# Start-up constant loads split into a small head and a later tail, with separate semaphores, a reordered constants layout and an early square-root on the Scalar engine

A Trainium2 kernel in raw Bass, reviewed for correctness before it was run.

## The reference

~~~python
import jax, jax.numpy as jnp
from jax import lax
import numpy as np
D_MODEL = 1024
BATCH = 1
SEQ = 512
DEPTH = 2
EPS = 1e-6
HEAD_DIM = 64
MIX_WIDTH = D_MODEL
N_GROUPS = 4
GROUP_WIDTH = MIX_WIDTH // N_GROUPS
POOL_WINDOWS = (2, 4, 8, 16)
POOL_GROUP = GROUP_WIDTH // len(POOL_WINDOWS)
SWA_Q_HEADS = GROUP_WIDTH // HEAD_DIM
SWA_KV_HEADS = 2
SWA_GQA = SWA_Q_HEADS // SWA_KV_HEADS
SWA_WINDOW = 128
SWA_BLOCK = SWA_WINDOW
CONV_WIDTH = 3
DIFF_HEADS = GROUP_WIDTH // HEAD_DIM
DIFF_QK_DIM = HEAD_DIM // 2
DIFF_V_DIM = HEAD_DIM
Q_BLOCK = 128
SPLITS = (GROUP_WIDTH,
          SWA_Q_HEADS * HEAD_DIM, SWA_KV_HEADS * HEAD_DIM, SWA_KV_HEADS * HEAD_DIM,
          GROUP_WIDTH, GROUP_WIDTH, GROUP_WIDTH,
          DIFF_HEADS * 2 * DIFF_QK_DIM, DIFF_HEADS * 2 * DIFF_QK_DIM, DIFF_HEADS * DIFF_V_DIM)
IN_PROJ_WIDTH = sum(SPLITS)
PEER_HEADS = 8
PEER_KEYS = 128
PEER_EXPERTS = PEER_KEYS * PEER_KEYS
PEER_QUERY_DIM = 256
PEER_HALF = PEER_QUERY_DIM // 2
PEER_TOPK = 16
PEER_TOKEN_BLOCK = 128
kernel_name = "hymba_pool_swa_conv_diff_peer"
def rms_norm(x, g):
    xf = x.astype(jnp.float32)
    y = xf * lax.rsqrt(jnp.mean(xf * xf, axis=-1, keepdims=True) + EPS)
    return (y * g.astype(jnp.float32)).astype(x.dtype)
def head_norm(y, g):
    b, s, w = y.shape
    nh = w // HEAD_DIM
    return rms_norm(y.reshape(b, s, nh, HEAD_DIM), g.reshape(nh, HEAD_DIM)).reshape(b, s, w)
def split_cols(z, sizes):
    out, off = [], 0
    for n in sizes:
        out.append(z[..., off:off + n])
        off += n
    return out
def alibi_slopes(n):
    return jnp.exp2(-8.0 * jnp.arange(1, n + 1, dtype=jnp.float32) / n)
def pool_mixer(p, w_pool):
    b, s, _ = p.shape
    pf = p.astype(jnp.float32).reshape(b, s, len(POOL_WINDOWS), POOL_GROUP)
    cs = jnp.cumsum(pf, axis=1)
    t = jnp.arange(s)
    pooled = []
    for gi, w in enumerate(POOL_WINDOWS):
        c = cs[:, :, gi]
        lagged = jnp.pad(c, ((0, 0), (w, 0), (0, 0)))[:, :s]
        cnt = jnp.minimum(t + 1, w).astype(jnp.float32)[None, :, None]
        pooled.append((c - lagged) / cnt)
    d = (jnp.stack(pooled, axis=2) - pf).astype(p.dtype)
    return jnp.einsum('bsgc,gcd->bsgd', d, w_pool).reshape(b, s, GROUP_WIDTH)
def swa_sink_attention(q, k, v, qn_g, kn_g, sinks, slopes):
    b, s, _ = q.shape
    nb = s // SWA_BLOCK
    q = rms_norm(q.reshape(b, s, SWA_KV_HEADS, SWA_GQA, HEAD_DIM), qn_g)
    k = rms_norm(k.reshape(b, s, SWA_KV_HEADS, HEAD_DIM), kn_g)
    v = v.reshape(b, s, SWA_KV_HEADS, HEAD_DIM)
    qb = q.reshape(b, nb, SWA_BLOCK, SWA_KV_HEADS, SWA_GQA, HEAD_DIM)
    def banded(a):
        ap = jnp.pad(a, ((0, 0), (SWA_BLOCK, 0), (0, 0), (0, 0)))
        blk = ap.reshape(b, nb + 1, SWA_BLOCK, SWA_KV_HEADS, HEAD_DIM)
        return jnp.concatenate([blk[:, :-1], blk[:, 1:]], axis=2)
    kb, vb = banded(k), banded(v)
    sc = jnp.einsum('bnqhgd,bnkhd->bhgnqk', qb, kb).astype(jnp.float32) * (HEAD_DIM ** -0.5)
    i = jnp.arange(SWA_BLOCK)[:, None]
    j = jnp.arange(2 * SWA_BLOCK)[None, :]
    dist = i + SWA_BLOCK - j
    kpos = jnp.arange(nb)[:, None, None] * SWA_BLOCK - SWA_BLOCK + j
    valid = (dist >= 0) & (dist < SWA_WINDOW) & (kpos >= 0)
    m_h = slopes.reshape(SWA_KV_HEADS, SWA_GQA)[None, :, :, None, None, None]
    sc = sc - m_h * dist.astype(jnp.float32)
    sc = jnp.where(valid[None, None, None], sc, -jnp.inf)
    sink = sinks.astype(jnp.float32).reshape(SWA_KV_HEADS, SWA_GQA)[None, :, :, None, None, None]
    mx = jnp.maximum(jnp.max(sc, axis=-1, keepdims=True), sink)
    e = jnp.exp(sc - mx)
    pr = e / (jnp.sum(e, axis=-1, keepdims=True) + jnp.exp(sink - mx))
    o = jnp.einsum('bhgnqk,bnkhd->bnqhgd', pr.astype(v.dtype), vb)
    return o.reshape(b, s, SWA_Q_HEADS * HEAD_DIM)
def short_conv_mixer(h, gate_b, gate_c, conv_w):
    z = gate_c * h
    y = lax.conv_general_dilated(z, conv_w[:, None, :].astype(z.dtype), window_strides=(1,),
                                 padding=[(CONV_WIDTH - 1, 0)],
                                 dimension_numbers=('NWC', 'WIO', 'NWC'),
                                 feature_group_count=GROUP_WIDTH)
    return gate_b * y
def diff_attention(q, k, v, qn_g, kn_g, lam, slopes):
    b, s, _ = q.shape
    nb = s // Q_BLOCK
    q = rms_norm(q.reshape(b, s, DIFF_HEADS, 2, DIFF_QK_DIM), qn_g)
    k = rms_norm(k.reshape(b, s, DIFF_HEADS, 2, DIFF_QK_DIM), kn_g)
    v = v.reshape(b, s, DIFF_HEADS, DIFF_V_DIM)
    qb = jnp.moveaxis(q.reshape(b, nb, Q_BLOCK, DIFF_HEADS, 2, DIFF_QK_DIM), 1, 0)
    kpos = jnp.arange(s)
    m_h = slopes[None, :, None, None, None]
    def block(args):
        qi, n = args
        qpos = n * Q_BLOCK + jnp.arange(Q_BLOCK)
        sc = jnp.einsum('bqhmd,bkhmd->bhmqk', qi, k).astype(jnp.float32) * (DIFF_QK_DIM ** -0.5)
        dist = qpos[:, None] - kpos[None, :]
        sc = sc - m_h * dist.astype(jnp.float32)
        sc = jnp.where(dist >= 0, sc, -jnp.inf)
        a = jax.nn.softmax(sc, axis=-1)
        w = a[:, :, 0] - lam * a[:, :, 1]
        return jnp.einsum('bhqk,bkhd->bqhd', w.astype(v.dtype), v)
    o = lax.map(block, (qb, jnp.arange(nb)))
    return jnp.moveaxis(o, 0, 1).reshape(b, s, DIFF_HEADS * DIFF_V_DIM)
def peer_ffn(xn, w_query, sub_keys, peer_u, peer_v):
    b, s, d = xn.shape
    t = b * s
    xt = xn.reshape(t, d)
    q = (xt @ w_query).reshape(t, PEER_HEADS, 2, PEER_HALF)
    sk = jnp.einsum('thcd,ckd->thck', q, sub_keys).astype(jnp.float32)
    top_s, top_i = lax.top_k(sk, PEER_TOPK)
    cand_s = top_s[:, :, 0, :, None] + top_s[:, :, 1, None, :]
    cand_i = top_i[:, :, 0, :, None] * PEER_KEYS + top_i[:, :, 1, None, :]
    cand_s = cand_s.reshape(t, PEER_HEADS, PEER_TOPK * PEER_TOPK)
    cand_i = cand_i.reshape(t, PEER_HEADS, PEER_TOPK * PEER_TOPK)
    best_s, best_pos = lax.top_k(cand_s, PEER_TOPK)
    idx = jnp.take_along_axis(cand_i, best_pos, axis=-1)
    gate = jax.nn.softmax(best_s, axis=-1)
    nblk = t // PEER_TOKEN_BLOCK
    def block(args):
        xb, ib, gb = args
        h = jnp.einsum('thkd,td->thk', peer_u[ib], xb).astype(jnp.float32)
        a = (gb * jax.nn.gelu(h, approximate=False)).astype(xb.dtype)
        return jnp.einsum('thk,thkd->td', a, peer_v[ib])
    out = lax.map(block, (xt.reshape(nblk, PEER_TOKEN_BLOCK, d),
                          idx.reshape(nblk, PEER_TOKEN_BLOCK, PEER_HEADS, PEER_TOPK),
                          gate.reshape(nblk, PEER_TOKEN_BLOCK, PEER_HEADS, PEER_TOPK)))
    return out.reshape(b, s, d).astype(xn.dtype)
def hybrid_layer(x, layer_idx, norm1_g, w_in, w_pool, swa_q_norm, swa_k_norm, swa_sinks, conv_w,
                 diff_q_norm, diff_k_norm, lam_q1, lam_k1, lam_q2, lam_k2, out_norm_g, w_out,
                 norm2_g, w_query, sub_keys, peer_u, peer_v):
    slopes = alibi_slopes(SWA_Q_HEADS + DIFF_HEADS)
    lam_init = 0.8 - 0.6 * float(np.exp(-0.3 * layer_idx))
    lam = (jnp.exp(jnp.sum(lam_q1.astype(jnp.float32) * lam_k1.astype(jnp.float32)))
           - jnp.exp(jnp.sum(lam_q2.astype(jnp.float32) * lam_k2.astype(jnp.float32))) + lam_init)
    xn = rms_norm(x, norm1_g)
    z = xn @ w_in
    p_a, q_b, k_b, v_b, h_c, b_c, c_c, q_d, k_d, v_d = split_cols(z, SPLITS)
    y_a = pool_mixer(p_a, w_pool)
    y_b = swa_sink_attention(q_b, k_b, v_b, swa_q_norm, swa_k_norm, swa_sinks, slopes[:SWA_Q_HEADS])
    y_c = short_conv_mixer(h_c, b_c, c_c, conv_w)
    y_d = diff_attention(q_d, k_d, v_d, diff_q_norm, diff_k_norm, lam, slopes[SWA_Q_HEADS:])
    g_a, g_b, g_c, g_d = split_cols(out_norm_g, (GROUP_WIDTH,) * N_GROUPS)
    y = jnp.concatenate([head_norm(y_a, g_a), head_norm(y_b, g_b), head_norm(y_c, g_c),
                         head_norm(y_d, g_d) * (1.0 - lam_init)], axis=-1)
    x = x + y @ w_out
    x = x + peer_ffn(rms_norm(x, norm2_g), w_query, sub_keys, peer_u, peer_v)
    return x
def setup_inputs(seed: int = 0) -> dict:
    key = jax.random.key(seed)
    ks = jax.random.split(key, 24)
    nrm = lambda k, shape, scale: jax.random.normal(k, shape, jnp.float32) * scale
    gain = lambda k, shape: 1.0 + 0.02 * jax.random.normal(k, shape, jnp.float32)
    L = DEPTH
    return {
        "x": nrm(ks[0], (BATCH, SEQ, D_MODEL), 1.0),
        "norm1_g": gain(ks[1], (L, D_MODEL)),
        "w_in": nrm(ks[2], (L, D_MODEL, IN_PROJ_WIDTH), D_MODEL ** -0.5),
        "w_pool": nrm(ks[3], (L, len(POOL_WINDOWS), POOL_GROUP, POOL_GROUP), POOL_GROUP ** -0.5),
        "swa_q_norm": gain(ks[4], (L, HEAD_DIM)),
        "swa_k_norm": gain(ks[5], (L, HEAD_DIM)),
        "swa_sinks": nrm(ks[6], (L, SWA_Q_HEADS), 1.0),
        "conv_w": nrm(ks[7], (L, CONV_WIDTH, GROUP_WIDTH), CONV_WIDTH ** -0.5),
        "diff_q_norm": gain(ks[8], (L, DIFF_QK_DIM)),
        "diff_k_norm": gain(ks[9], (L, DIFF_QK_DIM)),
        "lam_q1": nrm(ks[10], (L, DIFF_QK_DIM), 0.1),
        "lam_k1": nrm(ks[11], (L, DIFF_QK_DIM), 0.1),
        "lam_q2": nrm(ks[12], (L, DIFF_QK_DIM), 0.1),
        "lam_k2": nrm(ks[13], (L, DIFF_QK_DIM), 0.1),
        "out_norm_g": gain(ks[14], (L, MIX_WIDTH)),
        "w_out": nrm(ks[15], (L, MIX_WIDTH, D_MODEL), MIX_WIDTH ** -0.5),
        "norm2_g": gain(ks[16], (L, D_MODEL)),
        "w_query": nrm(ks[17], (L, D_MODEL, PEER_HEADS * PEER_QUERY_DIM), D_MODEL ** -0.5),
        "sub_keys": nrm(ks[18], (L, 2, PEER_KEYS, PEER_HALF), PEER_HALF ** -0.5),
        "peer_u": nrm(ks[19], (L, PEER_EXPERTS, D_MODEL), D_MODEL ** -0.5),
        "peer_v": nrm(ks[20], (L, PEER_EXPERTS, D_MODEL), PEER_HEADS ** -0.5),
    }
def reference(x, norm1_g, w_in, w_pool, swa_q_norm, swa_k_norm, swa_sinks, conv_w, diff_q_norm,
              diff_k_norm, lam_q1, lam_k1, lam_q2, lam_k2, out_norm_g, w_out, norm2_g, w_query,
              sub_keys, peer_u, peer_v):
    for l in range(DEPTH):
        x = hybrid_layer(x, l, norm1_g[l], w_in[l], w_pool[l], swa_q_norm[l], swa_k_norm[l],
                         swa_sinks[l], conv_w[l], diff_q_norm[l], diff_k_norm[l], lam_q1[l],
                         lam_k1[l], lam_q2[l], lam_k2[l], out_norm_g[l], w_out[l], norm2_g[l],
                         w_query[l], sub_keys[l], peer_u[l], peer_v[l])
    return x
_drawn_inputs = setup_inputs
def setup_inputs(seed=0):
    import zlib
    import numpy as np
    out = dict(_drawn_inputs(seed))
    spreads = {}
    factors = {'swa_q_norm': 2.946,
     'swa_k_norm': 2.768,
     'swa_sinks': 8.0,
     'diff_q_norm': 2.854,
     'diff_k_norm': 2.723}
    for name, (base, spread) in spreads.items():
        noise = np.random.default_rng([zlib.crc32(name.encode()), seed]).standard_normal(out[name].shape)
        drawn = base * np.exp(spread * noise) if base else spread * noise
        out[name] = __import__('jax').numpy.asarray(drawn.astype(out[name].dtype))
    for name, factor in factors.items():
        out[name] = (out[name] * factor).astype(out[name].dtype)
    return out
~~~

## The kernel before

This version passed the check below.

Parts that the change does not touch are left out, as marked.

~~~python
import math
from contextlib import ExitStack
from collections import namedtuple
from itertools import chain as chain_of
import numpy as np
import concourse.bass as bass
from concourse import mybir
DEPTH, SEQ, DM = 2, 512, 1024
P = 128
HALF = 256
TT = HALF // P
NBLK = 2 * DEPTH
KD = DM // P
EPS = 1e-6
PAD = 16
HEADS, TOPK, NKEYS = 8, 16, 128
CH = 4
CHUNKS = HEADS * TT * TOPK // CH
SLOTS = 10
NDIAG = 4
WS = 4
BIG = 3.0e38
MASK = -1.0e30
ZQB, ZKB, ZQD, ZKD = (0, 1), 2, (3, 4), (5, 6)
NORMED = 7
ZP, ZH, ZG, ZC = (7, 8), (9, 12), (10, 13), (11, 14)
NZ = 15
NV = 3
AHEAD = (4, 2)
Plan = namedtuple("Plan", "before z means conv pool squares sums")
FIRST = Plan((7, 8), {0: 9, 1: 10, 3: 11, 4: 12, 6: 13, 7: 14}, (1, 3), (4, 8), 5,
             {8: (0, 1, 2), 9: (3, 4, 5), 15: (6,), 16: (7,)}, 10)
LATER = Plan((), {a: 7 + a for a in range(8)}, (2, 4), (6, 8), 9,
             {9: (0, 1), 10: (2, 3), 11: (4, 5), 15: (6,), 16: (7,)}, 12)
YA = 6
EARLY_OUT = {13: (0, 1), 14: (2, 3), 15: (4, 5)}
EARLY_Q = 4
WBLOCKS = NZ + NV + 8 + 16
ITEMS = 16
YORDER = (4, 0, 1, 5, 2, 3, 6, 7)
SP_G1, SP_G2, SP_OG, SP_QKG, SP_CONV, SP_SINK, SP_LAM = 0, 8, 16, 24, 31, 37, 41
SP_N = SP_LAM + 128
CC_ID, CC_DB, CC_DD, CC_IOTA, CC_INVW, CC_CORR, CC_SLI, CC_EPS, CC_ID64 = (
    0, 128, 384, 896, 912, 914, 946, 950, 951)
QUAD = 64
GROUPS = 32
CC_S64 = CC_ID64 + QUAD
CC_S32 = CC_S64 + P + 30
CC_SPREAD = CC_S32 + P + 28
CC_N = CC_SPREAD + 4 * P
def norm_rows(n):
    n64 = n if n <= ZKB else n - NORMED
    return (2 * n64, 2) if n <= ZKB or n >= NORMED else (6 + 4 * (n - ZKB - 1), 4)
def spread_at(n):
    pair, i = (n // 2, n % 2) if n < NORMED else (4 + (n - NORMED) // 2, (n - NORMED) % 2)
    return slice(GROUPS * (pair % 4), GROUPS * (pair % 4 + 1)), CC_SPREAD + (2 * (pair // 4) + i) * P
def slope(h):
    return 2.0 ** -(h + 1)
def lam_init(layer):
    return 0.8 - 0.6 * float(np.exp(-0.3 * layer))
def layout_jobs(m):
    half, plan = m % 2, FIRST if m == 0 else LATER
    jobs = [(("xT", t, h), "dve", None) for t in range(TT) for h in range(2)]
    project = lambda i: (("z", i), "act", i if i < NORMED else NV + i)
    for i in range(NORMED + NV):
        jobs.append(project(i) if i < NORMED else (("v", i - NORMED), "act", i))
        if i == NORMED:
            jobs.append((("zs", 0), "act", None))
    jobs += [(("zb", j), "dve", None) for j in range(4)]
    scores = lambda a: [(("s", a, k), "dve", None) for k in range(1 if a < 8 else 2)]
    ahead = AHEAD[half]
    jobs += [project(i) for i in plan.before[:1]]
    for a in range(ahead):
        jobs += scores(a)
    jobs += [project(i) for i in plan.before[1:]]
    for a in range(ITEMS + 1):
        if a < ITEMS:
            jobs.append((("t", a), "act", None))
            if a + ahead < ITEMS:
                jobs += scores(a + ahead)
        if a:
            jobs.append((("o", a - 1), "act", None))
        if a in plan.z:
            jobs.append(project(plan.z[a]))
        if a == plan.pool:
# ... lines 86 to 106 left out
JOBS = [(m, name, by, w) for m in range(NBLK) for name, by, w in layout_jobs(m)]
JOB_AT = {(m, name): n for n, (m, name, _, _) in enumerate(JOBS)}
JOB_NTH = {}
for _m, _name, _by, _ in JOBS:
    JOB_NTH[_m, _name] = _by, 1 + sum(by == _by for by, _ in JOB_NTH.values())
WEIGHTS = [(m, name, w) for m, name, _, w in JOBS if w is not None]
W_AT = {(m, name): n for n, (m, name, _) in enumerate(WEIGHTS)}
W_FIRST = [next(n for n, (k, _, _) in enumerate(WEIGHTS) if k == m) for m in range(NBLK)]
BANKS = 6
# ... lines 116 to 119 left out
HEAD = 3 + NORMED + NV + 1 + ITEMS + 1 + 2 + 3
TAIL = [8, 8, 2] * (HEADS - EARLY_Q // 2) + [4] * EARLY_Q + [3] * 4
# ... lines 122 to 125 left out
def build(nc, x_d, wall_d, small_d, consts_d, g2b_d, late_d, uv_d, out_d):
    f32, u32 = mybir.dt.float32, mybir.dt.uint32
    ALU, ACT, AX = mybir.AluOpType, mybir.ActivationFunctionType, mybir.AxisListType.X
    ctx = ExitStack()
    with ctx:
        def sb(name, *shape, dt=f32):
            return ctx.enter_context(nc.sbuf_tensor(name, [P, *shape], dt))
        def sem(name):
            return ctx.enter_context(nc.semaphore(name))
# ... lines 135 to 150 left out
        w = sb("w", WS, KD, P)
        small = sb("small", DEPTH, SP_N)
        cc = sb("cc", CC_N)
        g2b = sb("g2b", DM)
        late = sb("late", 4, P)
        wpool, skt = late[:, 0:2, :], late[:, 2:4, :]
        sq_z = shared[:, 10 * HALF:(10 + NORMED) * HALF].rearrange("p (i t) -> p i t", t=HALF)
        sq_y = xnT
        sd = sb("sd", 2, HALF)
        pt_all = sb("pt", 1024)
        pt = [pt_all[:, :].rearrange("p (s k) -> p s k", s=n) for n in AHEAD]
        ss = sb("ss", 4)
        sdv = sb("sdv", 4)
        r1 = sb("r1", TT)
        r2 = sb("r2", SEQ // P)
        st = sb("st", AHEAD[0], 12)
        lam_t = sb("lam_t", DEPTH, 2, 32)
        lam_s = sb("lam_s", DEPTH, 2)
        lam_e = sb("lam_e", DEPTH, 2)
        neg_lam = sb("neg_lam", DEPTH)
        xc = sb("xc", DM)
        top_v = sb("top_v", 2, TOPK)
        top_i = sb("top_i", 2, TOPK, dt=u32)
        top_f = sb("top_f", 2, TOPK)
        scratch = sb("scratch", 768)
        hot = scratch[:, 0:512].rearrange("p (k a) -> p k a", a=TOPK)
        sc2 = scratch[:, 512:768].rearrange("p (c k) -> p c k", c=2)
        pool_sum = scratch[:, 0:2 * (PAD + HALF)].rearrange("p (i t) -> p i t", i=2)
        cand = sb("cand", TOPK, TOPK)
        cand2 = sb("cand2", TOPK, TOPK)
        best_v = sb("best_v", TOPK)
        best_p = sb("best_p", TOPK, dt=u32)
        pos_u = sb("pos_u", 2, TOPK, dt=u32)
        pos_f = sb("pos_f", 2, TOPK)
        ij = sb("ij", 2, TOPK)
        idx = sb("idx", 2, TOPK, dt=u32)
        neg_best = sb("neg_best", 1)
        gate_e = sb("gate_e", TOPK)
        gate_s = sb("gate_s", 2)
        gate = sb("gate", 2, TOPK)
        hdot = sb("hdot", 2, CH)
        gel = sb("gel", 2, CH)
        amp = sb("amp", 2, CH)
        diag = sb("diag", NDIAG, QUAD)
        bank = [ctx.enter_context(nc.psum_tensor(f"bank{i}", [P, 512], f32)) for i in range(BANKS)]
        ysum = ctx.enter_context(nc.psum_tensor("ysum", [P, DM], f32))
        s_const = sem("s_const")
        s_late = sem("s_late")
        s_wout = sem("s_wout")
        s_oy = sem("s_oy")
        s_oa = sem("s_oa")
        s_g2b = sem("s_g2b")
        s_xin = [sem(f"s_xin{t}") for t in range(TT)]
        s_xrest = sem("s_xrest")
        s_w = [sem(f"s_w{i}") for i in range(WS)]
        s_ready = sem("s_ready")
        s_done = {"act": sem("s_done_act"), "dve": sem("s_done_dve")}
        s_prep = sem("s_prep")
        s_lsum = sem("s_lsum")
        s_lexp = sem("s_lexp")
        s_sd = sem("s_sd")
        s_xn = sem("s_xn")
        s_sq = sem("s_sq")
        s_root = sem("s_root")
        s_pd = sem("s_pd")
        s_cv = sem("s_cv")
        s_nb = sem("s_nb")
        s_ex = sem("s_ex")
        s_pw = sem("s_pw")
        s_g = [sem(f"s_g{i}") for i in range(SLOTS)]
        s_idx = sem("s_idx")
        s_gm = sem("s_gm")
        s_ge = sem("s_ge")
        s_h = sem("s_h")
        s_hlast = sem("s_hlast")
        s_gl = sem("s_gl")
        s_gate = sem("s_gate")
        s_a = sem("s_a")
        s_dg = sem("s_dg")
        s_yc = sem("s_yc")
        s_x = sem("s_x")
        s_chain = sem("s_chain")
        s_out = sem("s_out")
        def ready(eng, m, name):
            eng.wait_ge(s_ready, JOB_AT[m, name] + 1)
        def done(eng, m, name):
            by, nth = JOB_NTH[m, name]
            eng.wait_ge(s_done[by], nth)
        def bank_of(m, name):
            return bank[JOB_AT[m, name] % BANKS]
        ident = cc[:, CC_ID:CC_ID + P]
        eps = cc[:, CC_EPS:CC_EPS + 1]
        ident64 = cc[:, CC_ID64:CC_ID64 + QUAD]
        CONSTS = 16 * 2
        def zcol(layer, first):
            return small[:, layer, first:first + 1]
        def z_home(i, half):
            c = half * HALF
            if i == ZKB:
                return kB[:, c:c + HALF]
            if i in ZKD:
                return kD[:, i - ZKD[0], c:c + HALF]
            if i in ZP:
                return pT[:, i - ZP[0], PAD + c:PAD + c + HALF]
            order = ZQB + ZQD + ZH + ZG + ZC
            return zt[:, order.index(i), :]
        def head_start(mixer, ran=0):
            for _ in range(HEAD - ran):
                next(mixer)
            return mixer
        WO = SLOTS - 4
        wout = gather[:, WO:SLOTS, :].rearrange("p s (i c k) -> p (s i) c k", i=2, c=KD)
        x2n = gather[:, WO - 1, 0:DM]
        def interleave(m, mixer, peer, first, slices_first=False):
            slices = work(m + 1) if m + 1 < NBLK else []
            rest = mixer(m + 1) if m + 1 < NBLK else iter(())
            if m == 0:
                slices = TAIL + slices
                rest = chain_of(first, rest)
            ran, spent, total = 0, 0, sum(slices)
            for c in range(CHUNKS):
                if not slices_first:
                    next(peer)
                while ran < len(slices) and spent * (CHUNKS - 2) < (c + 1) * total:
                    next(rest)
                    spent += slices[ran]
                    ran += 1
                if slices_first:
                    next(peer)
            for _ in peer:
                pass
            for _ in rest:
                pass
        block = ctx.enter_context(nc.Block())
        @block.sync
        def _(sp):
            x_t = x_d.rearrange("(t p) d -> p t d", p=P)
            sp.dma_start(x[:, 0, :], x_t[:, 0, :]).then_inc(s_xin[0], 16)
            sp.dma_start(small[:, :, :], small_d).then_inc(s_const, 16)
            sp.dma_start(cc[:, :], consts_d).then_inc(s_const, 16)
            sp.dma_start(x[:, 1, :], x_t[:, 1, :]).then_inc(s_xin[1], 16)
            def load_w(n):
                m, _, b = WEIGHTS[n]
                if n >= WS:
                    ready(sp, *WEIGHTS[n - WS][:2])
                sp.dma_start(w[:, n % WS, :, :], wall_d[m // 2, b]).then_inc(s_w[n % WS], 16)
            for n in range(WS):
                load_w(n)
            sp.dma_start(late[:, :, :], late_d[0]).then_inc(s_late, 16)
            sp.dma_start(g2b[:, :], g2b_d[0]).then_inc(s_g2b, 16)
            sp.dma_start(x[:, TT:, :], x_t[:, TT:, :]).then_inc(s_xrest, 16)
            for n in range(WS, len(WEIGHTS)):
                load_w(n)
                m = WEIGHTS[n][0]
                b = n - W_FIRST[m]
                if m == 0 and b in (8, 10, 12, 14):
                    i = b - 8
                    sp.dma_start(gather[:, WO + i // 2, :].rearrange("p (b c k) -> p b c k", b=2, c=KD),
                                 wall_d[0, NZ + NV + i:NZ + NV + i + 2].rearrange("b p c k -> p b c k")).then_inc(s_wout, 16)
                if m and m % 2 == 0 and b == WS:
                    ready(sp, m - 1, ("sk", 1, HEADS - 1))
                    sp.dma_start(late[:, :, :], late_d[m // 2]).then_inc(s_late, 16)
                if m and m % 2 == 0 and b == NZ + NV + 12:
                    sp.wait_ge(s_h, (m - 1) * CHUNKS + CHUNKS // 2 + 1)
                    sp.dma_start(g2b[:, :], g2b_d[m // 2]).then_inc(s_g2b, 16)
            first = SEQ // P * (DEPTH - 1)
            for t in range(SEQ // P):
                sp.wait_ge(s_x, first + t + 1)
                sp.dma_start(out_d[t * P:(t + 1) * P, :], x[:, t, :]).then_inc(s_out, 16)
            sp.wait_ge(s_out, 16 * (SEQ // P))
        @block.gpsimd
        def _(pool):
            for m in range(NBLK):
                for head in range(TT * HEADS):
                    g = m * TT * HEADS + head
                    pool.wait_ge(s_idx, g + 1)
                    for k in range(TOPK):
                        n = g * TOPK + k
                        if n >= SLOTS:
                            pool.wait_ge(s_yc, n - SLOTS + 1)
                        elif n == WO:
                            pool.wait_ge(s_oy, 4)
                        pool.indirect_dma_start(
                            gather[:, n % SLOTS, :], None, uv_d[m // 2],
                            bass.IndirectOffsetOnAxis(ap=idx[:, g % 2, k:k + 1], axis=0)
                        ).then_inc(s_g[n % SLOTS], 16)
        def mixer_pe(pe, m):
            layer, half = divmod(m, 2)
            t0 = half * TT
            plan = LATER if m else FIRST
# ... lines 341 to 353 left out
                    for k in range(4):
                        d = 4 * h + k
                        mm = nc.tensor.transpose(ps[:, k * P:(k + 1) * P], src[:, d * P:(d + 1) * P], ident)
                    mm.then_inc(s_ready, 1)
            def transposes(kind, which):
                yield
                for t in range(TT):
                    transpose_tile(kind, which, t, xn[:, t, :])
                    yield
            def project(name, tokens=slice(0, HALF)):
                wt = weights(name)
                ps = start(name)
                for d in range(KD):
                    mm = nc.tensor.matmul(ps[:, tokens], wt[:, d, :], xnT[:, d, tokens], start=d == 0, stop=d == KD - 1)
                mm.then_inc(s_ready, 1)
            def early_out(t, h, ns):
                for n in ns:
                    c = YORDER[n]
                    mm = nc.tensor.matmul(ysum[:, h * 512:(h + 1) * 512], yT[:, c, t * P:(t + 1) * P],
                                          wout[:, 4 * h:4 * h + 4, c, :], start=n == 0, stop=n == 7)
                if ns[-1] == 7:
                    mm.then_inc(s_oy, 1)
            def sum_squares(name, tiles):
                ps = start(name)
                for n in tiles:
                    pe.wait_ge(s_sq, 15 * m + n + 1)
                    row, groups = norm_rows(n)
                    first = CC_S64 + 30 - row if groups == 2 else CC_S32 + 28 - row
                    mm = nc.tensor.matmul(ps[:, 0:HALF], cc[:, first:first + P],
                                          sq_z[:, n, :] if n < NORMED else sq_y[:, n - NORMED, :],
                                          start=n == tiles[0], stop=n == tiles[-1])
                mm.then_inc(s_ready, 1)
            def spread(name, group, tiles):
                ps = start(name)
                pe.wait_ge(s_root, group)
                for i, n in enumerate(tiles):
                    rows, first = spread_at(n)
                    mm = nc.tensor.matmul(ps[:, i * HALF:(i + 1) * HALF], cc[rows, first:first + P],
                                          sd[rows, (group - 1) % 2, :], start=True, stop=True)
                mm.then_inc(s_ready, 1)
            if m == 0:
                pe.wait_ge(s_const, CONSTS)
            yield from transposes("xT", 0)
            done(pe, m, ("xT", TT - 1, 1))
            for i in range(NORMED + NV):
                if i < NORMED:
                    project(("z", i))
                else:
                    wt = weights(("v", i - NORMED))
                    ps = start(("v", i - NORMED))
                    for t in range(TT):
                        for d in range(KD):
                            mm = nc.tensor.matmul(ps[:, t * P:(t + 1) * P], xnT[:, d, t * P:(t + 1) * P], wt[:, d, :],
                                                  start=d == 0, stop=d == KD - 1)
                    mm.then_inc(s_ready, 1)
                if i == NORMED:
                    sum_squares(("zs", 0), range(NORMED))
                if i == NORMED + NV - 1:
                    for j in range(4):
                        spread(("zb", j), 3 * m + 1, range(2 * j, min(2 * j + 2, NORMED)))
                yield
            ahead = AHEAD[half]
            at, ptb = sc[half], pt[half]
            def attn_scores(a):
                swa, t, h, k0 = item(a, t0)
                tq, keys = (t - t0) * P, slice(k0 * P, (t + 1) * P)
                for mp in range(1 if swa else 2):
                    ps = start(("s", a, mp))
                    if swa:
                        rows = slice(64 * (h // 2), 64 * (h // 2) + 64)
                        q, k = zt[rows, h % 2, tq:tq + P], kB[rows, keys]
                    else:
                        row = 64 * (h % 2) + 32 * mp
                        rows = slice(row, row + 32)
                        q, k = zt[rows, 2 + h // 2, tq:tq + P], kD[rows, h // 2, keys]
                    nc.tensor.matmul(ps[:, 0:(t + 1 - k0) * P], q, k, start=True, stop=True).then_inc(s_ready, 1)
            for i in plan.before[:1]:
                project(("z", i))
            done(pe, m, ("zb", 3))
            for a in range(ahead):
                attn_scores(a)
            for i in plan.before[1:]:
                project(("z", i))
            yield
            for a in range(ITEMS + 1):
                if a < ITEMS:
                    swa, t, h, k0 = item(a, t0)
                    ps = start(("t", a))
                    pe.wait_ge(s_pw, ITEMS * m + a + 1)
                    for b in range(t + 1 - k0):
                        mm = nc.tensor.transpose(ps[:, b * P:(b + 1) * P], at[:, a % ahead, 0, b * P:(b + 1) * P], ident)
                    mm.then_inc(s_ready, 1)
                    if a + ahead < ITEMS:
                        attn_scores(a + ahead)
                if a:
                    swa, t, h, k0 = item(a - 1, t0)
                    ps = start(("o", a - 1))
                    done(pe, m, ("t", a - 1))
# ... lines 452 to 565 left out
                chunk_pe(pe, m * CHUNKS + c)
                yield
        @block.tensor
        def _(pe):
            first = head_start(mixer_pe(pe, 0))
            for _ in range(2):
                next(first)
            for m in range(NBLK):
                interleave(m, lambda n: mixer_pe(pe, n), peer_pe(pe, m), first, slices_first=True)
        def mixer_act(act, m):
            layer, half = divmod(m, 2)
            t0 = half * TT
            mean = 1.0 / DM
            plan = LATER if m else FIRST
            def x_rms_tile(which, t, spare):
                nc.scalar.activation(spare, x[:, t0 + t, :], ACT.Square, accum_out=ss[:, which + t:which + t + 1])\
                    .then_inc(s_actc, 1)
                actc[0] += 1
                act.wait_ge(s_actc, actc[0])
                nc.scalar.activation(sdv[:, which + t:which + t + 1], ss[:, which + t:which + t + 1], ACT.Sqrt,
                                     bias=eps, scale=mean).then_inc(s_sd, 1)
            def x_rms(which):
                for t in range(TT):
                    if m == 0 and which == 0:
                        act.wait_ge(s_xin[t], 16)
                    x_rms_tile(which, t, xn[:, t, :])
                for _ in range(TT + 1):
                    yield
            def square(n, dst, src):
                nc.scalar.activation(dst, src, ACT.Square).then_inc(s_sq, 1)
            def root(name, group):
                ready(act, m, name)
                if group >= 2:
                    pm, pg = divmod(group - 2, 3)
                    ready(act, pm, (("zb", 3), ("yb", 2), ("yb", 3))[pg])
                nc.scalar.activation(sd[:, group % 2, :], bank_of(m, name)[:, 0:HALF], ACT.Sqrt, bias=eps)\
                    .then_inc(s_done["act"], 1)
            def empty(name, out, in_):
                ready(act, m, name)
                nc.scalar.activation(out, in_, ACT.Copy).then_inc(s_done["act"], 1)
            if m == 0:
                act.wait_ge(s_const, CONSTS)
            elif m == 1:
                act.wait_ge(s_xrest, 16)
            elif layer:
                act.wait_ge(s_x, 2 * m - 2)
            if m:
                ready(act, m - 1, ("x2T", TT - 1, 1))
            yield from x_rms(0)
            for i in range(NORMED + NV):
                if i < NORMED:
                    empty(("z", i), z_home(i, half), bank_of(m, ("z", i))[:, 0:HALF])
                    done(act, m, ("z", i))
                    square(i, sq_z[:, i, :], z_home(i, half))
                else:
                    empty(("v", i - NORMED), vAll[:, t0:t0 + TT, (i - NORMED) * P:(i - NORMED + 1) * P],
                          bank_of(m, ("v", i - NORMED))[:, 0:HALF].rearrange("p (t c) -> p t c", t=TT))
                if i == NORMED:
                    root(("zs", 0), 3 * m)
                yield
            ahead = AHEAD[half]
            at, ptb = sc[half], pt[half]
            complete = {0: lambda: act.wait_ge(s_cv, 2 * m + 1), 1: lambda: done(act, m, ("pool", 1)),
                        3: lambda: act.wait_ge(s_cv, 2 * m + 2), 4: lambda: done(act, m, ("o", 7)),
                        6: lambda: done(act, m, ("o", 13)), 7: lambda: done(act, m, ("o", 15))}
            def square_y(n):
                if n in complete:
                    complete[n]()
                square(NORMED + n, sq_y[:, n, :], yT[:, YORDER[n], :])
            def attn_exp(a):
                swa, t, h, k0 = item(a, t0)
                s, cols = a % ahead, (t + 1 - k0) * P
                act.wait_ge(s_nb, ITEMS * m + a + 1)
                scale = (64 ** -0.5) * slope(h) if swa else (32 ** -0.5) * slope(4 + h)
                for mp in range(1 if swa else 2):
                    e = nc.scalar.activation(at[:, s, mp, 0:cols], at[:, s, mp, 0:cols], ACT.Exp,
                                             bias=st[:, s, 2 + mp:3 + mp], scale=scale,
                                             accum_out=st[:, s, 4 + mp:5 + mp])
                if swa:
                    e = nc.scalar.activation(st[:, s, 6:7], small[:, layer, SP_SINK + h:SP_SINK + h + 1], ACT.Exp,
                                             bias=st[:, s, 2:3])
                e.then_inc(s_ex, 1)
            def empty_z(i):
# ... lines 649 to 760 left out
        def peer_act(act, m):
            for c in range(CHUNKS):
# ... lines 763 to 769 left out
                yield
        actc = [0]
        s_actc = sem("s_actc")
        @block.scalar
        def _(act):
# ... lines 775 to 784 left out
        V = nc.vector
# ... lines 786 to 790 left out
        def mixer_dve(dve, m):
# ... lines 792 to 794 left out
            def normalise_tile(which, t, rr, out):
                dve.wait_ge(s_sd, 4 * m + which + t + 1)
                chain(dve, V.reciprocal(rr, sdv[:, which + t:which + t + 1]))
                V.tensor_scalar(out, x[:, t0 + t, :], rr, None, ALU.mult).then_inc(s_xn, 1)
            def turned_tile(kind, gain, t):
                for h in range(2):
                    ready(dve, m, (kind, t, h))
                    V.tensor_tensor(
                        xnT[:, 4 * h:4 * h + 4, t * P:(t + 1) * P],
                        bank_of(m, (kind, t, h))[:, :].rearrange("p (k c) -> p k c", k=4),
                        small[:, layer, gain + 4 * h:gain + 4 * h + 4].unsqueeze(2).to_broadcast([P, 4, P]),
                        ALU.mult).then_inc(s_done["dve"], 1)
            def normalise_x(which, kind, gain, rr):
# ... lines 808 to 851 left out
            def attn_bias(a):
# ... lines 853 to 855 left out
                for mp in range(1 if swa else 2):
                    ready(dve, m, ("s", a, mp))
                    bias = cc[:, CC_DB + 256 - cols:CC_DB + 256] if swa else cc[:, CC_DD + 512 - cols:CC_DD + 512]
                    V.tensor_tensor_reduce(out=at[:, s, mp, 0:cols], in0=bank_of(m, ("s", a, mp))[:, 0:cols], in1=bias,
                                           scale=1.0, scalar=-BIG, op0=ALU.add, op1=ALU.max,
                                           accum_out=st[:, s, mp:mp + 1]).then_inc(s_done["dve"], 1)
                done(dve, m, ("s", a, 0 if swa else 1))
                if swa:
                    chain(dve, V.tensor_scalar(st[:, s, 0:1], st[:, s, 0:1], scale, None, ALU.mult))
                    chain(dve, V.tensor_tensor(st[:, s, 0:1], st[:, s, 0:1],
                                               small[:, layer, SP_SINK + h:SP_SINK + h + 1], ALU.max))
                    V.tensor_scalar(st[:, s, 2:3], st[:, s, 0:1], -1.0, None, ALU.mult).then_inc(s_nb, 1)
                else:
# ... lines 869 to 885 left out
            def pool_tile(j):
                done(dve, m, ("z", ZP[j]))
                src = pT[:, j, c0:c0 + PAD + HALF]
                for lv in range(2 + 2 * j):
# ... lines 890 to 899 left out
                    if half == 0:
                        chain(dve, V.tensor_tensor(pd[rows, j, 0:PAD], dst[rows, PAD:2 * PAD],
                                                   cc[rows, CC_CORR + PAD * j:CC_CORR + PAD * (j + 1)], ALU.mult))
                        chain(dve, V.scalar_tensor_tensor(
                            pd[rows, j, 0:PAD], pd[rows, j, 0:PAD], cc[rows, CC_INVW + j:CC_INVW + j + 1],
                            pT[rows, j, PAD + c0:PAD + c0 + PAD], ALU.mult, ALU.subtract))
                    first = PAD if half == 0 else 0
                    e = V.scalar_tensor_tensor(pd[rows, j, first:HALF], dst[rows, PAD + first:PAD + HALF],
                                               cc[rows, CC_INVW + j:CC_INVW + j + 1],
                                               pT[rows, j, PAD + c0 + first:PAD + c0 + HALF], ALU.mult, ALU.subtract)
                    if part:
# ... lines 911 to 991 left out
        def route_experts(dve, m, head):
# ... lines 993 to 1002 left out
            chain(dve, V.tensor_tensor(
                hot[:, :, :], pos_f[:, :, :].rearrange("p c k -> p (c k)").unsqueeze(2).to_broadcast(both),
                cc[:, CC_IOTA:CC_IOTA + TOPK].unsqueeze(1).to_broadcast(both), ALU.is_equal))
            hot4 = hot[:, :, :].rearrange("p (c k) a -> p c k a", c=2)
            chain(dve, V.tensor_tensor(hot4, hot4, top_f[:, :, :].unsqueeze(2).to_broadcast([P, 2, TOPK, TOPK]), ALU.mult))
# ... lines 1008 to 1029 left out
            per_tile = CHUNKS // TT
            for c in range(CHUNKS):
                cg = m * CHUNKS + c
                t = (m % 2) * TT + c // per_tile
                head = c // 4
                if c % per_tile == 0:
                    if c == 0:
                        if m:
                            done(dve, m, ("out", 7))
                        dve.wait_ge(s_g2b, 16 * (layer + 1))
                    chain(dve, V.scalar_tensor_tensor(xc[:, :], x[:, t, :], r2[:, t:t + 1], g2b[:, :],
                                                      ALU.mult, ALU.mult))
                if cg >= 2:
                    dve.wait_ge(s_gl, cg - 1)
                for j in range(CH):
                    n = cg * CH + j
                    dve.wait_ge(s_g[n % SLOTS], 16 * (n // SLOTS + 1))
                    e = V.tensor_tensor_reduce(out=gather[:, n % SLOTS, 0:DM], in0=gather[:, n % SLOTS, 0:DM],
                                               in1=xc[:, :], scale=1.0, scalar=0.0, op0=ALU.mult, op1=ALU.add,
                                               accum_out=hdot[:, cg % 2, j:j + 1])
                    if cg == NBLK * CHUNKS - 1:
                        e.then_inc(s_hlast, 1)
                    elif j == CH - 1:
                        e.then_inc(s_h, 1)
                if c % per_tile == 0 and cg:
                    add_tile(cg // per_tile - 1)
                nm, nh = divmod(m * TT * HEADS + head + 1, TT * HEADS)
                if nm < NBLK:
                    if c % 4 == 0:
                        route_keys(dve, nm, nh)
                    elif c % 4 == 1:
                        route_experts(dve, nm, nh)
                    elif c % 4 == 3:
                        route_gate(dve, nm, nh)
                yield
            if m == NBLK - 1:
                add_tile(m * TT + 1)
        @block.vector
        def _(dve):
            V.memset(pT[:, :, 0:PAD], 0.0).then_inc(s_prep, 1)
            V.memset(cT[:, :, 0:PAD], 0.0).then_inc(s_prep, 1)
            dve.wait_ge(s_const, CONSTS)
            for layer in range(DEPTH):
                lam = small[:, layer, SP_LAM:SP_LAM + 128].rearrange("p (a b k) -> p a b k", a=2, b=2)
                chain(dve, V.tensor_tensor(lam_t[:, layer, :, :], lam[:, :, 0, :], lam[:, :, 1, :], ALU.mult))
            V.tensor_reduce(lam_s[:, :, :], lam_t[:, :, :, :], AX, ALU.add).then_inc(s_lsum, 1)
            mixer = mixer_dve(dve, 0)
            for _ in range(3):
                next(mixer)
            for layer in range(DEPTH):
                for n, i in enumerate(ZQB + ZQD):
                    gcol = zcol(layer, SP_QKG + i)
                    chain(dve, V.tensor_tensor(gcol, gcol, cc[:, CC_SLI + n:CC_SLI + n + 1], ALU.mult))
                og = small[:, layer, SP_OG + 6:SP_OG + 8]
                chain(dve, V.tensor_scalar(og, og, 1.0 - lam_init(layer), None, ALU.mult))
            dve.wait_ge(s_lexp, 1)
            for layer in range(DEPTH):
                chain(dve, V.tensor_tensor(neg_lam[:, layer:layer + 1], lam_e[:, layer, 1:2], lam_e[:, layer, 0:1],
                                           ALU.subtract))
                chain(dve, V.tensor_scalar(neg_lam[:, layer:layer + 1], neg_lam[:, layer:layer + 1],
                                           -lam_init(layer), None, ALU.add))
            first = head_start(mixer, 3)
            route_keys(dve, 0, 0)
            route_experts(dve, 0, 0)
            next(first)
            route_gate(dve, 0, 0)
            next(first)
            for m in range(NBLK):
                interleave(m, lambda n: mixer_dve(dve, n), peer_dve(dve, m), first)
def columns():
    a, qb, kb, vb, h, b, c, qd, kd, vd = np.cumsum([0, 256, 256, 128, 128, 256, 256, 256, 256, 256])
    r = np.arange
    heads = lambda first, hs: np.concatenate([first + 64 * h + r(64) for h in hs])
    tiles = [heads(qb, (0, 2)), heads(qb, (1, 3)), kb + r(128), qd + r(128), qd + 128 + r(128),
             kd + r(128), kd + 128 + r(128), vb + r(128), vd + r(128), vd + 128 + r(128),
             a + r(128), a + 128 + r(128)]
    for j in range(2):
        tiles += [first + 128 * j + r(128) for first in (h, b, c)]
    return np.concatenate(tiles)
def layout_weights(w_in, w_out, w_query):
    both = np.concatenate([w_in[:, :, columns()], w_out, w_query], axis=2)
    tiled = both.reshape(DEPTH, KD, P, WBLOCKS, P)
    return np.ascontiguousarray(tiled.transpose(0, 3, 2, 1, 4))
def layout_small(i):
    out = np.zeros((P, DEPTH, SP_N), np.float32)
    for l in range(DEPTH):
        s = out[:, l]
        s[:, SP_G1:SP_G1 + 8] = i["norm1_g"][l].reshape(8, P).T
        s[:, SP_G2:SP_G2 + 8] = i["norm2_g"][l].reshape(8, P).T
        s[:, SP_OG:SP_OG + 8] = i["out_norm_g"][l].reshape(8, P).T
        for n, name in enumerate(["swa_q_norm"] * 2 + ["swa_k_norm"] + ["diff_q_norm"] * 2 + ["diff_k_norm"] * 2):
            g = i[name][l]
            s[:, SP_QKG + n] = np.tile(g, P // g.size)
# ... lines 1123 to 1128 left out
def layout_consts():
    c = np.zeros((P, CC_N), np.float32)
    q = np.arange(P)[:, None]
    c[:, CC_ID:CC_ID + P] = np.eye(P)
    c[:, CC_S64:CC_S32] = np.where((np.arange(P + 30)[None] - 30) % GROUPS == q // 64, 1 / 64, 0)
    c[:, CC_S32:CC_SPREAD] = np.where((np.arange(P + 28)[None] - 28) % GROUPS == q // 32, 1 / 32, 0)
# ... lines 1135 to 1139 left out
    dist = q + 128 - np.arange(256)[None]
    c[:, CC_DB:CC_DB + 256] = np.where((dist >= 0) & (dist < 128), -dist * math.sqrt(64), MASK)
    dist = q + 384 - np.arange(512)[None]
    c[:, CC_DD:CC_DD + 512] = np.where(dist >= 0, -dist * math.sqrt(32), MASK)
    c[:, CC_IOTA:CC_IOTA + TOPK] = np.arange(TOPK)[None]
    for j in range(2):
        for part in range(2):
            win = 2 ** (2 * j + part + 1)
            rows = slice(64 * part, 64 * part + 64)
            c[rows, CC_INVW + j] = 1.0 / win
            c[rows, CC_CORR + PAD * j:CC_CORR + PAD * (j + 1)] = win / np.minimum(np.arange(PAD) + 1, win)
    for rows, base in ((slice(0, 64), 0), (slice(64, 128), 1)):
        for g in range(2):
            c[rows, CC_SLI + g] = 1.0 / slope(2 * base + g)
            c[rows, CC_SLI + 2 + g] = 1.0 / slope(4 + 2 * g + base)
    c[:, CC_EPS] = EPS
    c[:, CC_ID64:CC_ID64 + QUAD] = q % QUAD == np.arange(QUAD)[None]
    return c
def kernel(**inputs):
# ... lines 1159 to 1177 left out
    aps = [nc.dram_tensor(n, a.shape, mybir.dt.from_np(a.dtype), kind="ExternalInput").ap() for n, a in arrays.items()]
    out = nc.dram_tensor("y_out", (SEQ, DM), mybir.dt.float32, kind="ExternalOutput").ap()
# ... lines 1180 to 1183 left out
~~~

## The change

The change shortens the time before the first norm and the first transposes can start. The epsilon column moves to the front of `cc`, right behind the identity matrix, and the two are loaded as a 129-column head. The parameter block `small` and the rest of `cc` follow in their own DMAs, the tail queued after the first four weight blocks. Each engine waits only for the piece it needs first, and the Scalar engine runs a throwaway `Sqrt` on `eps` so that the function table is loaded while `x` is still arriving.

~~~diff
--- before.py
+++ after.py
@@ -39,10 +39,11 @@
 ITEMS = 16
 YORDER = (4, 0, 1, 5, 2, 3, 6, 7)
 SP_G1, SP_G2, SP_OG, SP_QKG, SP_CONV, SP_SINK, SP_LAM = 0, 8, 16, 24, 31, 37, 41
 SP_N = SP_LAM + 128
-CC_ID, CC_DB, CC_DD, CC_IOTA, CC_INVW, CC_CORR, CC_SLI, CC_EPS, CC_ID64 = (
-    0, 128, 384, 896, 912, 914, 946, 950, 951)
+CC_ID, CC_EPS, CC_DB, CC_DD, CC_IOTA, CC_INVW, CC_CORR, CC_SLI, CC_ID64 = (
+    0, 128, 129, 385, 897, 913, 915, 947, 951)
+CC_HEAD = CC_EPS + 1
 QUAD = 64
 GROUPS = 32
 CC_S64 = CC_ID64 + QUAD
 CC_S32 = CC_S64 + P + 30
@@ -193,8 +194,10 @@
         amp = sb("amp", 2, CH)
         diag = sb("diag", NDIAG, QUAD)
         bank = [ctx.enter_context(nc.psum_tensor(f"bank{i}", [P, 512], f32)) for i in range(BANKS)]
         ysum = ctx.enter_context(nc.psum_tensor("ysum", [P, DM], f32))
+        s_head = sem("s_head")
+        s_small = sem("s_small")
         s_const = sem("s_const")
         s_late = sem("s_late")
         s_wout = sem("s_wout")
         s_oy = sem("s_oy")
@@ -240,9 +243,8 @@
             return bank[JOB_AT[m, name] % BANKS]
         ident = cc[:, CC_ID:CC_ID + P]
         eps = cc[:, CC_EPS:CC_EPS + 1]
         ident64 = cc[:, CC_ID64:CC_ID64 + QUAD]
-        CONSTS = 16 * 2
         def zcol(layer, first):
             return small[:, layer, first:first + 1]
         def z_home(i, half):
             c = half * HALF
@@ -285,18 +287,19 @@
         @block.sync
         def _(sp):
             x_t = x_d.rearrange("(t p) d -> p t d", p=P)
             sp.dma_start(x[:, 0, :], x_t[:, 0, :]).then_inc(s_xin[0], 16)
-            sp.dma_start(small[:, :, :], small_d).then_inc(s_const, 16)
-            sp.dma_start(cc[:, :], consts_d).then_inc(s_const, 16)
+            sp.dma_start(cc[:, 0:CC_HEAD], consts_d[:, 0:CC_HEAD]).then_inc(s_head, 16)
             sp.dma_start(x[:, 1, :], x_t[:, 1, :]).then_inc(s_xin[1], 16)
+            sp.dma_start(small[:, :, :], small_d).then_inc(s_small, 16)
             def load_w(n):
                 m, _, b = WEIGHTS[n]
                 if n >= WS:
                     ready(sp, *WEIGHTS[n - WS][:2])
                 sp.dma_start(w[:, n % WS, :, :], wall_d[m // 2, b]).then_inc(s_w[n % WS], 16)
             for n in range(WS):
                 load_w(n)
+            sp.dma_start(cc[:, CC_HEAD:CC_N], consts_d[:, CC_HEAD:CC_N]).then_inc(s_const, 16)
             sp.dma_start(late[:, :, :], late_d[0]).then_inc(s_late, 16)
             sp.dma_start(g2b[:, :], g2b_d[0]).then_inc(s_g2b, 16)
             sp.dma_start(x[:, TT:, :], x_t[:, TT:, :]).then_inc(s_xrest, 16)
             for n in range(WS, len(WEIGHTS)):
@@ -391,9 +394,9 @@
                     mm = nc.tensor.matmul(ps[:, i * HALF:(i + 1) * HALF], cc[rows, first:first + P],
                                           sd[rows, (group - 1) % 2, :], start=True, stop=True)
                 mm.then_inc(s_ready, 1)
             if m == 0:
-                pe.wait_ge(s_const, CONSTS)
+                pe.wait_ge(s_head, 16)
             yield from transposes("xT", 0)
             done(pe, m, ("xT", TT - 1, 1))
             for i in range(NORMED + NV):
                 if i < NORMED:
@@ -406,8 +409,10 @@
                             mm = nc.tensor.matmul(ps[:, t * P:(t + 1) * P], xnT[:, d, t * P:(t + 1) * P], wt[:, d, :],
                                                   start=d == 0, stop=d == KD - 1)
                     mm.then_inc(s_ready, 1)
                 if i == NORMED:
+                    if m == 0:
+                        pe.wait_ge(s_const, 16)
                     sum_squares(("zs", 0), range(NORMED))
                 if i == NORMED + NV - 1:
                     for j in range(4):
                         spread(("zb", j), 3 * m + 1, range(2 * j, min(2 * j + 2, NORMED)))
@@ -603,9 +608,12 @@
             def empty(name, out, in_):
                 ready(act, m, name)
                 nc.scalar.activation(out, in_, ACT.Copy).then_inc(s_done["act"], 1)
             if m == 0:
-                act.wait_ge(s_const, CONSTS)
+                act.wait_ge(s_head, 16)
+                nc.scalar.activation(sdv[:, 0:1], eps, ACT.Sqrt).then_inc(s_actc, 1)
+                actc[0] += 1
+                act.wait_ge(s_actc, actc[0])
             elif m == 1:
                 act.wait_ge(s_xrest, 16)
             elif layer:
                 act.wait_ge(s_x, 2 * m - 2)
@@ -1067,16 +1075,17 @@
         @block.vector
         def _(dve):
             V.memset(pT[:, :, 0:PAD], 0.0).then_inc(s_prep, 1)
             V.memset(cT[:, :, 0:PAD], 0.0).then_inc(s_prep, 1)
-            dve.wait_ge(s_const, CONSTS)
+            dve.wait_ge(s_small, 16)
             for layer in range(DEPTH):
                 lam = small[:, layer, SP_LAM:SP_LAM + 128].rearrange("p (a b k) -> p a b k", a=2, b=2)
                 chain(dve, V.tensor_tensor(lam_t[:, layer, :, :], lam[:, :, 0, :], lam[:, :, 1, :], ALU.mult))
             V.tensor_reduce(lam_s[:, :, :], lam_t[:, :, :, :], AX, ALU.add).then_inc(s_lsum, 1)
             mixer = mixer_dve(dve, 0)
             for _ in range(3):
                 next(mixer)
+            dve.wait_ge(s_const, 16)
             for layer in range(DEPTH):
                 for n, i in enumerate(ZQB + ZQD):
                     gcol = zcol(layer, SP_QKG + i)
                     chain(dve, V.tensor_tensor(gcol, gcol, cc[:, CC_SLI + n:CC_SLI + n + 1], ALU.mult))
~~~

## The check

The check is the build for the chip, then a run in the instruction-level simulator with its race detector on. The run must end, and the outputs must be finite and agree with the reference within bounds. The ways it can end:

A. it passes
B. a data race: two accesses to the same memory (SBUF, PSUM or DRAM) that nothing orders, a PSUM bank conflict among them
C. a semaphore race: a wait that different increments can meet, or an increment or clear that is not ordered with a wait and can change what the wait sees
D. deadlock or hang: instructions wait on each other for ever, whether the build finds the cycle, the simulator stops, or the run times out
E. NaN or inf turns up in an output or on the way
F. wrong values: finite, but they differ from the reference by more than the check allows
G. a read of memory that was never written or still holds another tile's data, or an access out of bounds
H. the build refuses the kernel: no space, an operand or instruction that the hardware rules do not allow, or a check of the builder such as low-precision accumulation
I. the chip stops the program with an error

## The review, before the run

**Layout of `cc`.** The new offsets are ID 0–127, EPS 128, DB 129–384, DD 385–896, IOTA 897–912, INVW 913–914, CORR 915–946 (2·16), SLI 947–950 and ID64 from 951. Nothing overlaps. `CC_ID64` keeps its value, so S64, S32, SPREAD and `CC_N` (1841) do not move. `layout_consts` and the readers shown go by name. The two DMAs cover 0:129 and 129:1841, which is disjoint and complete.

**Semaphore counts.** `s_head`, `s_small` and `s_const` each receive one DMA's 16, and every wait is for 16. No wait can be met by a mixture of DMAs. The old `CONSTS` name is gone, and its three visible uses (PE, ACT, DVE) are all replaced. Two extra semaphores fit within the limit.

**SP order and deadlock.** `load_w(n)` for n < 4 takes no `ready` wait, so the `cc` tail is issued unconditionally. No engine's progress is needed to reach it. PE, ACT and DVE wait only on DMAs already queued without conditions, so no cycle appears.

**PE.** The first transposes read `ident`, columns 0–127, after `pe.wait_ge(s_head, 16)`. The projections read no constants. The first tail read is `sum_squares(("zs", 0), ...)` at `i == NORMED`, directly behind the new `pe.wait_ge(s_const, 16)`. `spread` at i = 9 and everything later follow it in program order.

**ACT.** It now waits for the head alone, and in the norm it reads only `eps` and `x`, the latter after `s_xin[t]`.
- Its read of `small` for the sinks, in `attn_exp`, sits after `act.wait_ge(s_nb, ...)`. DVE raises that semaphore after passing both `s_small` and `s_const`.
- The exponentials of lambda depend on `s_lsum`, which comes after DVE's `s_small` wait.
- Any later read of `cc` or `small`, such as for the diagonals, follows work from DVE or PE that is ordered after those waits.
- The kernel already relied on such transitive order.

**The warming `Sqrt`.** It writes `sdv[:, 0:1]`, which the real root for tile 0 writes again. ACT waits on `s_actc` in between, and `actc[0]` is raised with the increment, so later counts stay in step. DVE reads `sdv` only after `s_sd` ≥ 1, which only the real root raises. `actc` and `s_actc` are defined before the scalar block runs the generator. The omitted bias follows the existing `ACT.Square` calls. The input 1e-6 is finite and initialised.

**DVE.** `s_small` precedes the lambda products and the gain multiplies in `turned_tile`, which read only `small`. The three `next(mixer)` steps match the three yields of `transposes` on PE and of `x_rms` on ACT, so they should cover the first norm only. `normalise_tile` and `turned_tile` touch no `cc`. The new `dve.wait_ge(s_const, 16)` stands before the first tail read, `cc[:, CC_SLI + n:...]`, and before the attention biases, pooling and iota. In-place updates of `small` still follow its DMA.

**Concurrent access.** The tail DMA may land while PE and ACT read columns 0–128 of the same tensor. The bytes are disjoint in each partition, as with the separately loaded slices of `x`.

**Numerics and shapes.** Values and arithmetic are unchanged. The start addresses are fp32 multiples, and both slices span 128 partitions.

**Least trusted place.** The part of `normalise_x` that is not shown, executed in DVE's first three steps, deserves the least trust. A read of `cc` beyond column 128 there would now precede `s_const`. Its purpose and the matching yields argue against one. A leftover use of `CONSTS` in an omitted line would also break the build.

Chances: A 93%, B 2%, C 0.5%, D 1%, E 0.5%, F 0.5%, G 1.5%, H 1%, I 0%.

Forecast: A.

## The result

The version passed the check. It also gave the right result on a Trainium2 chip.

## Which parts matter

Each of these was run through the same check:

- the change without its part at lines 289 to 299 (from `sp.dma_start(small[:, :, :], small_d).then_inc(s_const, 16)`) of the kernel before: deadlocked ("DeadlockException: Deadlock detected! / simulate(): machine quiescent with 9 timeline(s) still parked — deadlock: /   core 0 I-13106: parked on SemWait { wait: SyncWait { sync_type: semaphore, id: 100, ant_name: Some("s_head"), wait_mode: sem_ge_imm, wait_value: Some(16), wait_reg: None }, receive_overhead_ns: 8 }")

## Why

The change replaces one 32-count `s_const` with three semaphores, `s_head`, `s_small` and `s_const`. Each is raised by 16 by exactly one DMA and waited on at 16. The version passed the simulator with its race detector on, so no unordered access was reported in that run.

**Every wait has its DMA.** On SP, the head load `sp.dma_start(cc[:, 0:CC_HEAD], consts_d[:, 0:CC_HEAD]).then_inc(s_head, 16)` and the `small` load come before any wait. The tail load follows four `load_w(n)` calls with n below `WS`, and these skip the `ready` wait. SP therefore issues all three loads without help from another engine.

**The run with that part left out.** The SP block was put back to its old form while the new waits stayed. The waiters are `pe.wait_ge(s_head, 16)` and `act.wait_ge(s_head, 16)`, each the first wait printed for its engine's start-up. There is no holder further on in the code: the only line that raised `s_head` was the removed load. The tool reports a `SemWait` parked on `s_head` with value 16, and nine timelines still parked. It does not name the engine of that instruction. By the code DVE would stop too, since nothing raises `s_small`. This run shows that the waits and the loads must move together. It says nothing about the placing of the waits.

**PE and the tail.** The first transposes need only `ident`, columns 0 to 127 of the 129-column head. The first tail read is the `cc[:, first:first + P]` operand in `sum_squares(("zs", 0), ...)`. Its other waits, `s_sq` included, lead back to ACT and to the first DVE steps, and neither of those waits on `s_const`. The new `pe.wait_ge(s_const, 16)` at `i == NORMED` is therefore the only wait on `s_const` ahead of that matmul.

**DVE.** Before its `s_const` wait, DVE forms the lambda products and takes three steps of the mixer. `turned_tile` reads `small`, covered by `s_small`, and `normalise_tile` reads `x` and `sdv`. The first printed tail read, `cc[:, CC_SLI + n:CC_SLI + n + 1]`, comes after the new wait. Placing that wait after the gain loop would leave the read unordered (not run).

**ACT.** The norm reads `eps`, column 128, which lies in the head. The sink exponent reads `small` behind `s_nb`, raised by DVE after both of its start-up waits.

**The warming `Sqrt`.** It writes `sdv[:, 0:1]`, raises `s_actc`, counts that in `actc[0]` and waits. The real root writes the same column later, and `normalise_tile` on DVE reads it behind `s_sd`. If `actc[0] += 1` had been forgotten, the wait after the first `ACT.Square` would ask for one increment too few. The warm-up's own increment could then meet it, and the root could read `ss` too early (not run).

**Layout.** The new offsets tile 0 to 950 without overlap and keep `CC_ID64` at 951, so the later tables do not move. Agreement with the reference supports that the writers and readers of `cc` moved together.

**What is not settled.** The left-out lines of `normalise_x` are covered only by the pass. No run removes either of the later `s_const` waits or the warm-up. No timing is shown, so the gain from an earlier start is unmeasured.

## On a chip

This version also gave the right result on a Trainium2 chip. The Trainium skill's page "DMA: Bandwidth & Descriptors" says that two DMAs in flight on one semaphore can meet a wait before the earlier one has landed; by the code each start-up load of constants now has its own semaphore.

## The review in hindsight

The forecast was right. The deciding step was following each engine to its first read past column 128: "The first tail read is `sum_squares(("zs", 0), ...)` at `i == NORMED`" for PE, and the `CC_SLI` read for DVE. The count of three yields against three `next(mixer)` calls supported the place of the late DVE wait, though DVE's own yields in `normalise_x` are not printed. The deadlock check, that `load_w(n)` for n < 4 takes no `ready` wait, was also closed by a line.

One step was looser than the rest: "Any later read of `cc` or `small`, such as for the diagonals, follows work from DVE or PE that is ordered after those waits." It cites no line, although ACT as printed does not wait on `s_const` or `s_small` itself. The sinks and lambda were traced; that remainder was asserted, and the pass bears it out only as a whole. Naming the unprinted part of `normalise_x` as the least trusted place was fair.

## What to carry to other kernels

When one load is split so that engines can start sooner, list for each engine the first read of each piece and find the wait in front of it, because an engine that used to wait for everything may now wait for only a part. Give each piece its own semaphore: the Trainium skill's DMA page warns that in-flight DMAs sharing one can satisfy a wait early. Move the increments and the waits together; the run with only the loads put back left a wait on `s_head` that nothing could meet.
